# A change to a kernel

A Trainium2 kernel in raw Bass. Each change is traced through the code before it is run; then its result is given, and at the end why.

## The inputs

From the reference program:

~~~python
D_MODEL = 1024
BATCH = 1
SEQ = 256
DEPTH = 2
DEC_BATCH = 8
DEC_SEQ = 1
PAST_LEN = 2048
PAGE_SIZE = 128
MIX_WIDTH = D_MODEL
BRANCH = MIX_WIDTH // 4
S5_CH = 16
S5_GROUPS = BRANCH // S5_CH
S5_STATE = 64
HG_HEADS = 4
HG_DK = BRANCH // HG_HEADS
HG_DV = BRANCH // HG_HEADS
GLA_HEADS = 4
GLA_DK = BRANCH // (2 * GLA_HEADS)
GLA_DV = BRANCH // GLA_HEADS
GLA_LOWRANK = 16
GLA_TAU = 16.0
RET_HEADS = 4
RET_DK = BRANCH // (2 * RET_HEADS)
RET_DV = BRANCH // RET_HEADS
GATED_CHUNK = 16
RET_CHUNK = 64
ROPE_BASE = 10000.0
EPS = 1e-6
SPLIT_WIDTHS = (BRANCH, BRANCH,
                BRANCH, BRANCH, BRANCH, BRANCH,
                GLA_HEADS * GLA_DK, GLA_HEADS * GLA_DK, BRANCH, GLA_LOWRANK, BRANCH,
                RET_HEADS * RET_DK, RET_HEADS * RET_DK, BRANCH, BRANCH)
N_IN = sum(SPLIT_WIDTHS)
kernel_name = 'hybrid_s5_hgrn2_gla_retnet_step'
~~~

The reference program's inputs, by name, type and shape:

~~~text
x_prompt: float32 [1, 256, 1024]
x_sample: float32 [8, 1, 1024]
state_s5_re: float32 [2, 8, 16, 64]
state_s5_im: float32 [2, 8, 16, 64]
state_hgrn: float32 [2, 8, 4, 64, 64]
state_gla: float32 [2, 8, 4, 32, 64]
state_ret: float32 [2, 8, 4, 32, 64]
norm_w: float32 [2, 1024]
final_norm_w: float32 [1024]
w_in: float32 [2, 1024, 3088]
w_out: float32 [2, 1024, 1024]
s5_lam_re: float32 [2, 16, 64]
s5_lam_im: float32 [2, 16, 64]
s5_log_step: float32 [2, 16]
s5_b_re: float32 [2, 16, 64, 16]
s5_b_im: float32 [2, 16, 64, 16]
s5_c_re: float32 [2, 16, 16, 64]
s5_c_im: float32 [2, 16, 16, 64]
s5_d: float32 [2, 256]
s5_w_glu: float32 [2, 256, 256]
hgrn_lb_logits: float32 [2, 256]
hgrn_norm_w: float32 [2, 256]
gla_w_gate_up: float32 [2, 16, 128]
gla_b_gate: float32 [2, 128]
gla_norm_w: float32 [2, 256]
ret_norm_w: float32 [2, 256]
~~~

## The kernel

This version passes the check below. Parts that the changes do not touch are left out, as marked.

~~~python
from contextlib import ExitStack
import numpy as np
import concourse.bass as bass
from concourse import mybir
F32 = mybir.dt.float32
I32 = mybir.dt.int32
F32R = mybir.dt.float32r
ALU = mybir.AluOpType
ACT = mybir.ActivationFunctionType
P = 128
DEPTH = 2
D = 1024
KT = D // P
TP = 256
NS = 8
TT = TP + NS
NCH = 25
NZ = 8
NP = NCH - NZ
BL = 32
NB = TP // BL
NL = 5
SL = 4
SC = TP // SL
S5T = 8
NPW = SL + 1
# ... lines 27 to 38 left out
CHUNKS = [768, 896, 2048, 512, 640, 1536, 1664, 1024, 1152, 1792, 1920, 2320, 2448, 2576, 2704, 0, 128,
          256, 384, 1280, 1408, 2064, 2192, 2832, 2960]
# ... lines 41 to 50 stand in the diff
for _n, _w in _CW:
    CW[_n] = (_at, _at + _w)
# ... lines 53 to 55 left out
def constants():
    p = np.arange(P)
    t = {}
# ... lines 59 to 67 stand in the diff
    for i in p:
        if i % 32 < half:
            rot[i + half, i] = -1.0
# ... lines 71 to 79 stand in the diff
    t["gamma"] = np.exp(lg)[:, None]
    t["mult"] = np.tile(np.concatenate([np.arange(NPW), np.arange(SC)])[None, :], (P, 1))
# ... lines 82 to 94 left out
    for lev in range(NL):
# ... lines 96 to 99 left out
def build(nc, xt, w_in, w_out, par_d, s5m, w_glu, w_up, s5_in, hg_in, gla_in, ret_in, cst, msk,
          y_out, s5p_out, hgp_out, glap_out, retp_out, s5s_out, hgs_out, glas_out, rets_out):
    with ExitStack() as ctx:
        def sb(name, *shape, dt=F32):
            return ctx.enter_context(nc.sbuf_tensor(name, [P, *shape], dt))
        def sem(name):
            return ctx.enter_context(nc.semaphore(name))
# ... lines 107 to 110 left out
        zs = sb("zs", KT, TT)
        h = zs
        parm = sb("parm", Q_END)
# ... lines 114 to 121 stand in the diff
        eb = sb("eb", 3, TT)
# ... lines 123 to 127 left out
        r2 = ke[:, 0:2, :]
# ... lines 129 to 131 left out
        krt = kdr[:, TP:].rearrange("p (b c) -> p b c", b=2)
# ... lines 133 to 146 stand in the diff
        vt = tok[:, 0:12 * P].rearrange("p (b t c) -> p b t c", b=2, t=6)
        ket = tok[:, 12 * P:18 * P].rearrange("p (b t c) -> p b t c", b=2, t=3)
        s3 = sb("s3", 3, NB + 1, 64)
        retf = sb("retf", 64)
# ... lines 151 to 157 stand in the diff
        lbt = sb("lbt", 2, 4)
# ... lines 159 to 163 left out
        sinc, cosc = sb("sinc", S5T, SC), sb("cosc", S5T, SC)
# ... lines 165 to 174 left out
        bb_re, bb_im, bb_t = (lev[:, i * 1024:i * 1024 + 1024].rearrange("p (s j c) -> p s j c", s=S5T, j=SL) for i in range(3))
        ca_re = sb("ca_re", S5T, NPW, 32)
# ... lines 177 to 186 stand in the diff
        s5f = sb("s5f", 2, S5T)
        sv = [lev[:, 512 * i:512 * i + 512] for i in range(4)]
        NY = S5T * (NS + SC)
        yb, yt2 = lev[:, 3072:3072 + NY], lev[:, 3072 + NY:3072 + 2 * NY]
        yg = u
# ... lines 192 to 195 left out
        wk = ctx.enter_context(nc.psum_tensor("wk", [P, 5, 512], F32))
        def c(name):
            return cs[:, CW[name][0]:CW[name][1]]
        x_in = [sem(f"x_in{i}") for i in range(2)]
        par_in, small_in = sem("par_in"), sem("small_in")
        cst_in = [sem(f"cst_in{i}") for i in range(3)]
        w_in_sem = [sem(f"w_slot{i}") for i in range(RING)]
        wup_in, angles_ready = sem("wup_in"), sem("angles_ready")
        wg_in = sem("wg_in")
        s5m_in = [sem(f"s5m_in{i}") for i in range(DEPTH)]
        state_out = sem("state_out")
# ... lines 207 to 212 stand in the diff
        ms_done, proj_done, lrup_done, s5v_done, diag_done, lvl_done, tr_done, kv_done = (
            sem(n) for n in ("ms_done", "proj_done", "lrup_done", "s5v_done", "diag_done", "lvl_done", "tr_done", "kv_done"))
        rot_done, rsc_done, y_done, vb_done, o_done, rst_done, so_done, glu_done = (
            sem(n) for n in ("rot_done", "rsc_done", "y_done", "vb_done", "o_done", "rst_done", "so_done", "glu_done"))
        mean_done, var_done, out_done, gtr_done, kt_done = (
            sem(n) for n in ("mean_done", "var_done", "out_done", "gtr_done", "kt_done"))
        act_step, sq_ready, rstd_ready, chunk_evac, l_ready, k3_ready, eb_ready, lexp_ready, tr_evac = (
            sem(n) for n in ("act_step", "sq_ready", "rstd_ready", "chunk_evac", "l_ready", "k3_ready", "eb_ready", "lexp_ready", "tr_evac"))
        gtr_evac, sin_ready, y_evac, tanh_ready, glu_tanh, osq_ready, ors_ready, lb_act, lb2_act = (
            sem(n) for n in ("gtr_evac", "sin_ready", "y_evac", "tanh_ready", "glu_tanh", "osq_ready", "ors_ready", "lb_act", "lb2_act"))
        dve_step, h_ready, t_ready, ls_ready, b_ready, de_ready, ld_ready, ql_ready, att_ready, lvl_used = (
            sem(n) for n in ("dve_step", "h_ready", "t_ready", "ls_ready", "b_ready", "de_ready", "ld_ready", "ql_ready", "att_ready", "lvl_used"))
        lb_ready, ph_ready, tab_ready, tmat_ready, u_ready, s5v_used, s_ready, ke_ready, qv_ready = (
            sem(n) for n in ("lb_ready", "ph_ready", "tab_ready", "tmat_ready", "u_ready", "s5v_used", "s_ready", "ke_ready", "qv_ready"))
        s3_ready, rqm_ready, attr_ready, kvb_ready, ss_ready, tin_ready, yg_ready, qm_ready, vb_used, ym_ready = (
            sem(n) for n in ("s3_ready", "rqm_ready", "attr_ready", "kvb_ready", "ss_ready", "tin_ready", "yg_ready", "qm_ready", "vb_used", "ym_ready"))
        o_ready, mean_used, mix_ready, out_used, fin_ready, st_ready, lm_ready, zero_ready = (
            sem(n) for n in ("o_ready", "mean_used", "mix_ready", "out_used", "fin_ready", "st_ready", "lm_ready", "zero_ready"))
        pool_step, bb_ready, ca_ready, fs_ready, vd_ready, q4_ready, s5s_part, set_ready = (
            sem(n) for n in ("pool_step", "bb_ready", "ca_ready", "fs_ready", "vd_ready", "q4_ready", "s5s_part", "set_ready"))
        def chain(eng, steps):
            last = [None, {}]
            def step(ins, signal=None):
                s = signal if signal is not None else steps
                n = last[1].get(s.name, 0) + 1
                last[1][s.name] = n
                ins.then_inc(s, 1)
                last[0] = (s, n)
            def settle():
                eng.wait_ge(*last[0])
# ... lines 243 to 245 left out
        def qrt(ap, q):
            return ap[32 * q:32 * q + 32]
# ... lines 248 to 277 left out
        def ring_bank(layer, i):
            return pr[(layer * USES + i) % 3]
# ... lines 280 to 322 left out
        def _(pe):
            use = [0]
            def product(dst, done, operand_ready=None):
                for half in range(2):
# ... lines 327 to 329 left out
                    for n in range(KH):
# ... lines 331 to 333 left out
                        for p, (w, a) in enumerate(((w_hi, a_hi), (w_hi, a_lo), (w_lo, a_hi))):
                            mm = nc.tensor.matmul(dst, w[:, slot, n, :], a[:, k, :],
# ... lines 336 to 343 stand in the diff
                ring_free(pe, layer, i)
                product(ring_bank(layer, i)[:, 0:TT], proj_done,
                        (lambda k: part_ready(pe, 2 * layer, k)) if i == 0 else None)
            def low_rank(layer):
                pe.wait_ge(chunk_evac, layer * NCH + C_LR + 1)
# ... lines 349 to 352 left out
            def s5_turn(layer):
                pe.wait_ge(bb_ready, layer + 1)
                pe.wait_ge(attr_ready, layer + 1)
                for r in range(4):
                    for n in range(4):
                        src = (bb_re, bb_im)[r // 2][:, 4 * (r % 2) + n, :, :]
                        mm = nc.tensor.transpose(wk[:, r, P * n:P * n + P], src.rearrange("p j c -> p (j c)"), c("ident"))
# ... lines 360 to 428 stand in the diff
                    pe.wait_ge(tr_evac, layer * 6 + r)
                else:
                    if layer:
                        pe.wait_ge(o_ready, layer * 4)
                for n, t in enumerate(tiles):
                    mm = nc.tensor.transpose(wk[:, 4, P * n:P * n + P], t, c("ident"))
                mm.then_inc(tr_done, 1)
# ... lines 436 to 441 stand in the diff
                        rows = slice(32 * j, 32 * j + 32)
                        for hd in range(4):
                            t, hh = hd // 2, hd % 2
# ... lines 445 to 447 left out
                        for hd in range(4):
                            mm = nc.tensor.matmul(wk[32 * hd:32 * hd + 32, j, (3 * blk + 2) * 64:(3 * blk + 2) * 64 + 64],
# ... lines 450 to 452 left out
                mm.then_inc(kv_done, 1)
            def rotate(layer):
                pe.wait_ge(chunk_evac, layer * NCH + C_RK + 1)
                pe.wait_ge(lvl_used, layer * NL + 4)
                for n in range(2):
                    mm = nc.tensor.matmul(wk[:, 2 + n, 0:TT], c("rot"), r2[:, n, :], start=True, stop=True)
                mm.then_inc(rot_done, 1)
            def ret_scores(layer):
                pe.wait_ge(rqm_ready, layer + 1)
                pe.wait_ge(s3_ready, layer + 1)
                for hd in range(4):
                    rows = slice(64 * (hd // 2), 64 * (hd // 2) + 64)
                    nc.tensor.matmul(wk[:, hd, 0:TP], r2[rows, 1, 0:P], rqm[rows, hd % 2, 0:TP], start=True, stop=True)
                    mm = nc.tensor.matmul(wk[:, hd, TP:384], r2[rows, 1, P:TP], rqm[rows, hd % 2, P:TP], start=True, stop=True)
                mm.then_inc(rsc_done, 1)
            def sample_v(layer, n):
# ... lines 469 to 477 stand in the diff
                                              start=(t == 0), stop=(t == 1))
                mm.then_inc(vb_done, 1)
            def outputs(layer):
                pe.wait_ge(vb_used, layer + 1)
                pe.wait_ge(lvl_used, layer * NL + NL)
                pe.wait_ge(qm_ready, layer + 1)
                pe.wait_ge(tr_evac, layer * 6 + 6)
                for kind in range(2):
# ... lines 486 to 496 stand in the diff
                                q = qm[:, 4 * kind + 2 * t + hh, BL * b:BL * b + BL]
                                mm = nc.tensor.matmul(wk[rows, kind, TP * t + BL * b:TP * t + BL * b + BL], st, q,
                                                      start=False, stop=(t == 1 and b == NB - 1), skip_group_check=True)
                    mm.then_inc(o_done, 1)
                for t in range(2):
                    for hh in range(2):
                        rows = slice(64 * hh, 64 * hh + 64)
# ... lines 504 to 507 left out
                mm.then_inc(o_done, 1)
# ... lines 509 to 541 left out
                    nc.tensor.matmul(ring_bank(layer, i)[:, 0:TT], c("mean64"), o[:, 4 + t, :], start=True, stop=True)\
# ... lines 543 to 547 left out
                    nc.tensor.matmul(ring_bank(layer, i)[:, 0:TT], c("mean64"), osq[:, t, :], start=True, stop=True)\
# ... lines 549 to 555 left out
            for layer in range(DEPTH):
                mean_square(layer)
                for i in range(NCH):
# ... lines 559 to 566 stand in the diff
                        pe.wait_ge(ke_ready, layer + 1)
# ... lines 568 to 572 left out
                    if i == C_RK:
# ... lines 574 to 579 stand in the diff
                        pe.wait_ge(chunk_evac, layer * NCH + C_RV1 + 1)
# ... lines 581 to 584 left out
                    if i == NP:
# ... lines 586 to 593 stand in the diff
                    if i == NP + 5:
# ... lines 595 to 608 left out
        def _(act):
# ... lines 610 to 634 left out
            def split_weights(chunk):
                if chunk >= DEPTH * (NCH + KT):
                    return
                for j in (2 * chunk, 2 * chunk + 1):
                    act.wait_ge(w_in_sem[j % RING], 16 * (j // RING + 1))
                    half_used(act, j - WSLOTS)
                    step(fn(w_hi[:, j % WSLOTS, :, :], wring[:, j % RING, :, :], ACT.Copy), whi_ready)
            def split_operand(n):
                for k in range(KT):
# ... lines 644 to 647 left out
                    else:
                        act.wait_ge(mix_ready, n // 2 * KT + k + 1)
                        if k == 0:
                            act.wait_ge(proj_done, (n // 2 + 1) * NCH)
                    step(fn(a_hi[:, k, :], zs[:, k, :], ACT.Copy), ahi_ready)
            def evac(layer, i, dst):
                act.wait_ge(proj_done, layer * NCH + i + 1)
                m = dst.shape[0]
                step(fn(dst, ring_bank(layer, i)[0:m, 0:TT], ACT.Copy), chunk_evac)
                split_weights(layer * (NCH + KT) + i + 2)
# ... lines 658 to 663 stand in the diff
                settle()
                step(fn(lbt[:, :, 1], lbt[:, :, 1], ACT.Exp, scale=-1.0))
# ... lines 666 to 691 left out
            def decays(layer):
                act.wait_ge(b_ready, layer + 1)
                step(fn(eb[:, :, :], tl, ACT.Exp), eb_ready)
                act.wait_ge(de_ready, layer + 1)
# ... lines 696 to 702 stand in the diff
                step(fn(dst, wk[:, 4, 0:n] if len(dst.shape) == 2 else
                        wk[:, 4, 0:n].rearrange("p (a b) -> p a b", a=dst.shape[1]) if len(dst.shape) == 3 else
# ... lines 705 to 710 left out
            def silu(layer, i):
                act.wait_ge(proj_done, layer * NCH + i + 1)
# ... lines 713 to 719 left out
            for layer in range(DEPTH):
# ... lines 721 to 731 left out
                    use_logs()
# ... lines 733 to 742 stand in the diff
                level_exp(layer, 0)
# ... lines 744 to 791 left out
        def _(dve):
# ... lines 793 to 912 left out
            def s5_b(layer):
                L = slice(S5T * layer, S5T * layer + S5T)
# ... lines 915 to 928 left out
            def s5_within(layer):
# ... lines 930 to 933 left out
                step(nc.vector.memset(m4[:, :, 0:1], 0.0))
# ... lines 935 to 941 stand in the diff
                    step(stt(out=tmat[:, s, :], in0=c("rev"), scalar=par(Q_S5D + layer * S5T + s), in1=tmat[:, s, :],
                             op0=ALU.mult, op1=ALU.add), tmat_ready if s == S5T - 1 else None)
            def s5_relay(layer):
                dve.wait_ge(chunk_evac, layer * NCH + C_U1 + 1)
                if layer:
                    dve.wait_ge(y_done, layer * 2)
# ... lines 948 to 970 stand in the diff
                settle()
# ... lines 972 to 974 left out
                settle()
# ... lines 976 to 995 stand in the diff
                settle()
# ... lines 997 to 1010 left out
                step(tt(ke[:, :, 0:TP].rearrange("p a (b t) -> p a b t", t=BL),
                        bb[:, :, :, BL - 1:BL].to_broadcast([P, 3, NB, BL]), bb, ALU.subtract), de_ready)
# ... lines 1013 to 1020 stand in the diff
                step(tt(d[:, :, :, 0, :], mid, b[:, :, :, 0, :], ALU.subtract), ld_ready)
            def level_operands(layer, n):
# ... lines 1023 to 1063 stand in the diff
                    dve.wait_ge(stored, layer)
                dve.wait_ge(tr_evac, layer * 6 + 4)
# ... lines 1066 to 1107 left out
                step(tt(fl, fl, kvb, ALU.add), ss_ready)
            def gather_outputs(layer):
# ... lines 1110 to 1116 stand in the diff
                for hd in range(4):
                    step(cp(qrt(retf, hd), qrt(wk, hd)[:, 3, 64 * hd:64 * hd + 64]), st_ready if hd == 3 else None)
                dve.wait_ge(so_done, layer + 1)
                for hh in range(2):
                    rows = slice(64 * hh, 64 * hh + 64)
# ... lines 1122 to 1132 left out
            def s5_back(layer):
# ... lines 1134 to 1136 left out
                yv = yb.rearrange("p (t s k) -> p t s k", t=2, s=4)
# ... lines 1138 to 1145 stand in the diff
                step(stt(out=glu[:, :, :], in0=glu[:, :, :], scalar=1.0, in1=yg[:, :, :], op0=ALU.add, op1=ALU.mult))
# ... lines 1147 to 1161 left out
                lower_parts(2 * layer + 1)
# ... lines 1163 to 1175 stand in the diff
            s5_phases()
            for layer in range(DEPTH):
                scale_x(layer, Q_NORM + layer * KT, h_ready)
                if layer == 0:
                    lower_bounds()
                    dve.wait_ge(cst_in[1], 16)
                gate(layer)
# ... lines 1183 to 1193 stand in the diff
                step(tt(ke[:, :, 0:TP], ke[:, :, 0:TP], k3[:, :, 0:TP], ALU.mult), ke_ready)
# ... lines 1195 to 1213 stand in the diff
                s5_relay(layer)
# ... lines 1215 to 1223 left out
                s5_mix(layer)
# ... lines 1225 to 1230 stand in the diff
            step, settle = chain(pool, pool_step)
            tt, cp = nc.gpsimd.tensor_tensor, nc.gpsimd.tensor_copy
# ... lines 1233 to 1255 left out
            def s5_samples(layer):
                L = slice(S5T * layer, S5T * layer + S5T)
                a_r = are[:, L, 1:2].to_broadcast([P, S5T, NS])
                a_i = aim[:, L, 1:2].to_broadcast([P, S5T, NS])
                s_r, s_i = s5i[:, layer, 0, :, :], s5i[:, layer, 1, :, :]
                if layer == 0:
                    pool.wait_ge(small_in, 48)
                step(tt(s5t[:, 0, :, :], s_r, a_r, ALU.mult))
# ... lines 1264 to 1271 stand in the diff
            def split_weights(last):
                for j in range(split[0], 2 * min(last + 1, DEPTH * (NCH + KT))):
                    pool.wait_ge(whi_ready, j + 1)
                    half_used(pool, j - WSLOTS)
                    step(tt(w_lo[:, j % WSLOTS, :, :], wring[:, j % RING, :, :],
                            w_hi[:, j % WSLOTS, :, :].bitcast(F32), ALU.subtract), wlo_ready)
                    split[0] = j + 1
# ... lines 1279 to 1293 left out
            def sample_gates(layer):
                pool.wait_ge(eb_ready, layer * 2 + 1)
                pool.wait_ge(rqm_ready, layer + 1)
                pool.wait_ge(ss_in[layer], 48)
                step(cp(f4[:, 0:3, :], eb[:, :, TP:TT]))
# ... lines 1299 to 1314 stand in the diff
            split = [0]
            for layer in range(DEPTH):
# ... lines 1317 to 1321 left out
                if layer == 0:
                    for n in range(2):
                        pool.wait_ge(cst_in[n], 16)
# ... lines 1325 to 1367 left out
def layouts(d):
    f = {k: np.ascontiguousarray(a) for k, a in d.items()}
    L = DEPTH
# ... lines 1371 to 1384 left out
    heads = np.stack([f["hgrn_norm_w"].reshape(L, 2, P), f["gla_norm_w"].reshape(L, 2, P),
                      f["ret_norm_w"].reshape(L, 2, P)], 1)
    skip = np.tile(f["s5_d"].reshape(L, S5T, 1, 32), (1, 1, 4, 1))
    step = np.repeat(f["s5_log_step"][:, :, None], 64, 2)
# ... lines 1389 to 1407 left out
def kernel(**inputs):
# ... lines 1409 to 1417 left out
    L = DEPTH
# ... lines 1419 to 1429 left out
~~~

## The check

Each version is built for the chip and then run in the instruction-level simulator with its race detector on. The run must end, and the outputs must be finite and agree with the reference within bounds. A version can fail by a data race, a semaphore race, a deadlock, NaN or inf, wrong values, a read of memory that it has not written, or a refusal by the build. The simulator fills memory that was never written with NaN and refuses most reads of bytes that still belong to an earlier tile. The race detector takes semaphore waits and drains, with what follows from them, as order. Queue order serves between TensorE's matmuls and transposes, except in the row-tile case below; on another engine it does not order a compute instruction's write after an earlier compute instruction's read, whatever the distance. It also counts as data races, when nothing orders them, two engines on one PSUM bank and 32-partition quadrant, reads included; two matmuls from different row tiles of one tiling mode into one bank and quadrant; and two Pool instructions in which different Q7 cores both read or both write the same 16 partitions, the cores being counted from each operand's start partition. A wait on an engine's compute instruction covers its earlier compute instructions. Most reads of SBUF or PSUM bytes last written under another tensor's name are refused, padding included.

## Change 1, to the kernel above

~~~diff
--- before.py
+++ after.py
@@ -41,10 +41,10 @@
 (Q_NORM, Q_FINAL, Q_LOGIT, Q_GLAB, Q_HEADG, Q_S5D, Q_LR, Q_LI, Q_LS, Q_END) = np.cumsum(
     [0, DEPTH * KT, KT, DEPTH * 2, DEPTH, DEPTH * 6, DEPTH * S5T, DEPTH * S5T, DEPTH * S5T,
      DEPTH * S5T]).tolist()
-_CW = [("m64", 2), ("m32", 4), ("m2", 2), ("gamma", 1), ("mult", NPW + SC),
+_CW = [("m64", 2), ("m32", 4), ("m32q", 4), ("m2", 2), ("gamma", 1), ("mult", NPW + SC),
        ("reset", 3 * TT), ("ident", P), ("rot", P),
        ("cos", TT), ("sin", TT), ("kdec", TP), ("decay", 4 * TP),
-       ("mean64", P), ("ones64", P), ("sel_a", P), ("sel_b", P), ("rev", P), ("eye64", 64)]
+       ("pair", P), ("sel_a", P), ("sel_b", P), ("mean64", P), ("rev", P), ("eye64", 64)]
 CST_PARTS = ("m64", "reset", "cos")
 CW = {}
 _at = 0
@@ -59,9 +59,9 @@
     t["ident"] = np.eye(P)
     same64 = (p[:, None] // 64 == p[None, :] // 64)
     t["mean64"] = same64 / 64.0
-    t["ones64"] = same64 * 1.0
-    t["sel_a"] = (p[:, None] // 64 == p[None, :] // 32) * 1.0
-    t["sel_b"] = (p[:, None] // 64 + 2 == p[None, :] // 32) * 1.0
+    t["sel_a"] = (p[:, None] // 64 == p[None, :] // 32) / 64.0
+    t["sel_b"] = (p[:, None] // 64 + 2 == p[None, :] // 32) / 64.0
+    t["pair"] = (p[:, None] // 32 % 2 == p[None, :] // 64) * 1.0
     t["rev"] = ((p[:, None] % 32 == p[None, :] % 32) & (3 - p[:, None] // 32 == p[None, :] // 32)) * 1.0
     half = 16
     rot = np.zeros((P, P))
@@ -71,9 +71,10 @@
         else:
             rot[i - half, i] = 1.0
     t["rot"] = rot
-    t["eye64"] = (p[:, None] % 64 == np.arange(64)[None, :]) * 1.0
+    t["eye64"] = (p[:, None] % 64 == np.arange(64)[None, :]) * 64.0
     t["m64"] = (p[:, None] // 64 == np.arange(2)[None, :]) * 1.0
     t["m32"] = (p[:, None] // 32 == np.arange(4)[None, :]) * 1.0
+    t["m32q"] = t["m32"] * 32 ** -0.5
     t["m2"] = ((p[:, None] // 32) % 2 == np.arange(2)[None, :]) * 1.0
     log_gamma = np.log1p(-np.exp2(-5.0 - np.arange(4)))
     lg = log_gamma[p // 32]
@@ -114,8 +115,8 @@
         cs = sb("cs", CN)
         masks = sb("masks", NL, 64, dt=I32)
         ones_d = sb("ones_d", P)
-        qraw = sb("qraw", TT)
-        qv = sb("qv", 4, TT)
+        qv = sb("qv", 8, TT)
+        q3, qk = zs[:, 0:3, :], zs[:, 3:6, :]
         gates = sb("gates", 6, TT)
         x3, tl = gates[:, 0:3, :], gates[:, 3:6, :]
         k3 = sb("k3", 3, TT)
@@ -133,14 +134,13 @@
         ptmp = kdr[:, 0:S5T // 4 * NPW * 32].rearrange("p (s n c) -> p s n c", s=S5T // 4, n=NPW)
         qm = sb("qm", 8, TP)
         rs = qm[:, :, :].rearrange("p a t -> p (a t)")[:, 0:6 * TT].rearrange("p (a t) -> p a t", a=6)
-        lev = sb("lev", 4224)
-        dl = [lev[:, 768 * i:768 * i + 768].rearrange("p (g t) -> p g t", g=3) for i in range(2)]
-        kl = [lev[:, 1536 + 768 * i:2304 + 768 * i].rearrange("p (g t) -> p g t", g=3) for i in range(2)]
-        ql = [lev[:, 3072 + 512 * i:3584 + 512 * i].rearrange("p (g t) -> p g t", g=4) for i in range(2)]
+        lev = sb("lev", 3 * 3 * TP + 2 * 8 * P)
+        dl = [lev[:, 768 * i:768 * i + 768].rearrange("p (g t) -> p g t", g=3) for i in range(3)]
+        ql = [lev[:, 2304 + 1024 * i:3328 + 1024 * i].rearrange("p (g t) -> p g t", g=8) for i in range(2)]
         kvb = lev[:, 0:2048]
         vd = lev[:, 2048:3072].rearrange("p (g n) -> p g n", g=2)
         osq = lev[:, 2048:2048 + 6 * TT].rearrange("p (g t) -> p g t", g=6)
-        att = sb("att", 2, 4, 2, P)
+        att = sb("att", 2, 8, P)
         attr = gates[:, :, :].rearrange("p a t -> p (a t)")[:, 0:4 * 384].rearrange("p (a t) -> p a t", a=4)
         rt1, rt2 = gates[:, 0:2, :], gates[:, 2:4, :]
         tok = sb("tok", 18 * P)
@@ -151,7 +151,6 @@
         ss = sb("ss", 4, NS, 64)
         f4 = sb("f4", 4, NS)
         k4 = sb("k4", 4, NS)
-        q4 = sb("q4", 4, NS)
         qs_hg = sb("qs_hg", 2, NS, 2)
         qs_gr = sb("qs_gr", 2, NS, 4)
         lbc = sb("lbc", 2, 2, 3)
@@ -177,10 +176,9 @@
         ca_im = sb("ca_im", S5T, NPW, 32)
         gtr = qm[:, :, :].rearrange("p a t -> p (a t)").rearrange("p (n s m) -> p n s m", n=2, s=S5T)
         tmat = sb("tmat", S5T, P)
-        ub = sb("ub", S5T, NS + SC)
-        us0 = sb("us0", S5T, NS)
-        sr = sb("sr", S5T, NS + SC + 1)
-        si = sb("si", S5T, NS + SC + 1)
+        ub = sb("ub", S5T, NS + SC + NS)
+        sr = sb("sr", S5T, SC + NS)
+        si = sb("si", S5T, SC + NS)
         s5i = sb("s5i", DEPTH, 2, S5T, NS)
         s5n = sb("s5n", 2, S5T, NS)
         s5t = sb("s5t", 4, S5T, NS)
@@ -207,6 +205,7 @@
         s5s_used, s5f_ready, r2_used = (sem(n) for n in ("s5s_used", "s5f_ready", "r2_used"))
         ss_in = [sem(f"ss_in{i}") for i in range(DEPTH)]
         out_sem = sem("out_sem")
+        sum_ready, diag_used = sem("sum_ready"), sem("diag_used")
         whi_ready, wlo_ready, half_done = sem("whi_ready"), sem("wlo_ready"), sem("half_done")
         ahi_ready, alo_pool, alo_dve = sem("ahi_ready"), sem("alo_pool"), sem("alo_dve")
         stored = sem("stored")
@@ -336,8 +335,12 @@
                                                   start=(k == 0 and p == 0), stop=(k == KT - 1 and p == 2))
                     mm.then_inc(done if half else half_done, 1)
             def mean_square(n):
+                if n:
+                    pe.wait_ge(sum_ready, n)
+                    nc.tensor.matmul(wk[:, 0, 0:TT], ones_d[:, :], h[:, 0, :], start=True, stop=True).then_inc(ms_done, 1)
+                    return
                 for k in range(KT):
-                    pe.wait_ge(sq_ready, n * KT + k + 1)
+                    pe.wait_ge(sq_ready, k + 1)
                     mm = nc.tensor.matmul(wk[:, 0, 0:TT], ones_d[:, :], h[:, k, :], start=(k == 0), stop=(k == KT - 1))
                 mm.then_inc(ms_done, 1)
             def project(layer, i):
@@ -360,69 +363,60 @@
                     mm.then_inc(gtr_done, 1)
             def s5_response(layer):
                 pe.wait_ge(ca_ready, layer + 1)
-                pe.wait_ge(gtr_evac, layer * 4 + 4)
+                pe.wait_ge(tr_evac, layer * 6 + 6)
                 for s in range(S5T):
                     for n, (b, ca) in enumerate(((bb_re, ca_re), (bb_im, ca_im))):
-                        mm = nc.tensor.matmul(wk[0:32, 2 + s // 4, P * (s % 4):P * (s % 4) + P], b[:, s, 0, :],
+                        mm = nc.tensor.matmul(wk[32 * (s // 4):32 * (s // 4) + 32, 4, P * (s % 4):P * (s % 4) + P], b[:, s, 0, :],
                                               ca[:, s, 0:SL, :].rearrange("p j c -> p (j c)"),
                                               start=(n == 0), stop=(n == 1))
                 mm.then_inc(kt_done, 1)
             def s5_inputs(layer):
                 pe.wait_ge(u_ready, layer + 1)
-                pe.wait_ge(tr_evac, layer * 6 + 6)
+                pe.wait_ge(gtr_evac, layer * 4 + 4)
                 for n in range(2):
                     for s in range(S5T):
-                        nc.tensor.matmul(wk[:, n, SC * s:SC * s + SC], gtr[:, n, s, :], ub[:, s, NS:],
-                                         start=True, stop=True)
-                for n in range(2):
-                    for s in range(S5T):
-                        mm = nc.tensor.matmul(wk[:, 4, 64 * n + NS * s:64 * n + NS * s + NS], gtr[:, n, s, :], us0[:, s, :],
+                        a = (NS + SC) * (s % 4)
+                        mm = nc.tensor.matmul(wk[:, 2 * n + s // 4, a:a + NS + SC], gtr[:, n, s, :], ub[:, s, 0:NS + SC],
                                               start=True, stop=True)
                 mm.then_inc(s5v_done, 1)
             def s5_outputs(layer, n):
                 if n == 0:
                     pe.wait_ge(s_ready, layer + 1)
                 if n == 0:
-                    pe.wait_ge(s5s_used, layer + 1)
+                    pe.wait_ge(tmat_ready, layer + 1)
                 if n:
                     pe.wait_ge(y_evac, layer * 2 + 1)
                 for s in range(4 * n, 4 * n + 4):
                     dst = wk[:, 4, 72 * (s - 4 * n):72 * (s - 4 * n) + 72]
-                    nc.tensor.matmul(dst, tmat[:, s, :], ub[:, s, :], start=True, stop=False)
-                    nc.tensor.matmul(dst, ca_re[:, s, 1:NPW, :].rearrange("p j c -> p (j c)"), sr[:, s, 0:72],
+                    nc.tensor.matmul(dst, tmat[:, s, :], ub[:, s, NS:], start=True, stop=False)
+                    nc.tensor.matmul(dst, ca_re[:, s, 1:NPW, :].rearrange("p j c -> p (j c)"), sr[:, s, :],
                                      start=False, stop=False)
-                    mm = nc.tensor.matmul(dst, ca_im[:, s, 1:NPW, :].rearrange("p j c -> p (j c)"), si[:, s, 0:72],
+                    mm = nc.tensor.matmul(dst, ca_im[:, s, 1:NPW, :].rearrange("p j c -> p (j c)"), si[:, s, :],
                                           start=False, stop=True)
                 mm.then_inc(y_done, 1)
             def diagonal(layer):
                 pe.wait_ge(qv_ready, layer + 1)
+                pe.wait_ge(lvl_used, layer * NL + NL)
                 if layer == 0:
-                    pe.wait_ge(cst_in[1], 16)
                     pe.wait_ge(cst_in[2], 16)
-                    pe.wait_ge(small_in, 48)
-                pe.wait_ge(k3_ready, layer + 1)
-                for blk in range(2):
-                    for g in range(2):
-                        rows = slice(64 * g, 64 * g + 64)
-                        for i in range(4):
-                            mm = nc.tensor.matmul(wk[:, 2 * blk + g, P * i:P * i + P],
-                                                  k3[rows, min(i, 2), P * blk:P * blk + P],
-                                                  qv[rows, i, P * blk:P * blk + P], start=True, stop=True)
+                for t in range(2):
+                    a = slice(TP * t, TP * t + TP)
+                    nc.tensor.matmul(wk[:, 0, a], c("mean64"), qk[:, t, 0:TP], start=True, stop=True)
+                    mm = nc.tensor.matmul(wk[:, 1, a], c("pair")[64 * t:64 * t + 64, :], qk[64 * t:64 * t + 64, 2, 0:TP], start=True, stop=True)
                 mm.then_inc(diag_done, 1)
             def level(layer, n):
                 pe.wait_ge(ql_ready, layer * NL + n + 1)
-                if n < 2:
-                    pe.wait_ge(att_ready, layer * 4 + (2 if n == 0 else 4))
-                else:
+                if n >= 2:
                     pe.wait_ge(lvl_used, layer * NL + n - 1)
-                for g in range(2):
-                    rows = slice(64 * g, 64 * g + 64)
-                    for i in range(4):
-                        for blk in range(2):
-                            a = (2 * i + blk) * 64
-                            mm = nc.tensor.matmul(wk[:, 2 * (n % 2) + g, a:a + 64],
-                                                  kl[n % 2][rows, min(i, 2), P * blk:P * blk + P],
-                                                  ql[n % 2][rows, i, 64 * blk:64 * blk + 64], start=True, stop=True)
+                bank = 2 * (n % 2)
+                for blk in range(2):
+                    S, T = slice(P * blk, P * blk + P), slice(64 * blk, 64 * blk + 64)
+                    for t in range(2):
+                        a = P * (2 * t + blk)
+                        nc.tensor.matmul(wk[:, bank, a:a + P], dl[n % 3][:, t, S], ql[n % 2][:, 2 * t:2 * t + 2, T],
+                                         start=True, stop=True)
+                    mm = nc.tensor.matmul(wk[:, bank + 1, TP * blk:TP * blk + TP], dl[n % 3][:, 2, S], ql[n % 2][:, 4:8, T],
+                                          start=True, stop=True)
                 mm.then_inc(lvl_done, 1)
             def turn(layer, r, tiles):
                 if r:
@@ -436,6 +430,7 @@
             def block_states(layer):
                 pe.wait_ge(tr_evac, layer * 6 + 4)
                 pe.wait_ge(r2_used, layer + 1)
+                pe.wait_ge(diag_used, layer + 1)
                 pe.wait_ge(lvl_used, layer * NL + NL)
                 for blk in range(2):
                     for j in range(4):
@@ -469,9 +464,8 @@
                 pe.wait_ge(vd_ready, layer * 3 + n + 1)
                 if n == 0:
                     pe.wait_ge(s5v_used, layer + 1)
-                    pe.wait_ge(tmat_ready, layer + 1)
                     for t in range(2):
-                        mm = nc.tensor.matmul(wk[:, t, :], c("ones64"), vd[:, t, :], start=True, stop=True)
+                        mm = nc.tensor.matmul(wk[:, t, :], c("mean64"), vd[:, t, :], start=True, stop=True)
                 else:
                     for t in range(2):
                         mm = nc.tensor.matmul(wk[:, 1 + n, :], c(("sel_a", "sel_b")[t]), vd[:, t, :],
@@ -486,11 +480,11 @@
                     for t in range(2):
                         for hh in range(2):
                             rows = slice(64 * hh, 64 * hh + 64)
-                            g, i = (hh, t) if kind == 0 else (t, 2 + hh)
                             vtile = 2 * kind + t
                             for blk in range(2):
                                 nc.tensor.matmul(wk[rows, kind, TP * t + P * blk:TP * t + P * blk + P],
-                                                 vt[:, blk, vtile, rows], att[:, g, i, blk, :],
+                                                 vt[:, blk, vtile, rows],
+                                                 att[:, kind, 4 * t + 2 * blk + hh if kind == 0 else 4 * blk + 2 * t + hh, :],
                                                  start=(t == 0 and blk == 0), stop=False, skip_group_check=True)
                             for b in range(1, NB):
                                 st = s3[:, t if kind == 0 else 2, b, :]
@@ -559,8 +553,6 @@
                     project(layer, i)
                     if i == C_Q0:
                         low_rank(layer)
-                    if i == C_I0:
-                        diagonal(layer)
                     if C_I1 <= i < C_I1 + NL:
                         level(layer, i - C_I1)
                     if i == C_GV0:
@@ -574,6 +566,7 @@
                         turn(layer, 3, [v[:, 2 + t, P * b:P * b + P] for b in range(2) for t in range(2)])
                     if i == C_RV0:
                         rotate(layer)
+                        diagonal(layer)
                     if i == C_RV1:
                         block_states(layer)
                     if i == C_U0:
@@ -586,8 +579,8 @@
                         ret_scores(layer)
                     if i == NP + 1:
                         s5_turn(layer)
+                        s5_response(layer)
                     if i == NP + 2:
-                        s5_response(layer)
                         s5_inputs(layer)
                     if i == NP + 4:
                         sample_v(layer, 0)
@@ -658,6 +651,12 @@
             def sines(s, c):
                 step(fn(s[:, :, :], s[:, :, :], ACT.Sin, scale=TWO_PI))
                 step(fn(c[:, :, :], c[:, :, :], ACT.Sin, scale=TWO_PI), sin_ready)
+            def evac_heads(layer, i, t, heads, masks):
+                act.wait_ge(proj_done, layer * NCH + i + 1)
+                for n in range(heads.shape[1]):
+                    step(fn(heads[:, n, :], ring_bank(layer, i)[:, 0:TT], ACT.Copy, scale=c(masks)[:, n:n + 1]))
+                step(fn(q3[:, t, :], ring_bank(layer, i)[:, 0:TT], ACT.Copy, scale=64.0 if t < 2 else 32 ** -0.5), chunk_evac)
+                split_weights(layer * (NCH + KT) + i + 2)
             def lower_bounds():
                 act.wait_ge(lb_ready, 1)
                 step(fn(lbt[:, :, 1], lbt[:, :, 0], ACT.Abs))
@@ -696,7 +695,7 @@
                 step(fn(ke[:, :, 0:TP], ke[:, :, 0:TP], ACT.Exp), eb_ready)
             def level_exp(layer, n):
                 act.wait_ge(ld_ready, layer * NL + n + 1)
-                step(fn(dl[n % 2], dl[n % 2], ACT.Exp), lexp_ready)
+                step(fn(dl[n % 3], dl[n % 3], ACT.Exp), lexp_ready)
             def turned(layer, r, dst):
                 act.wait_ge(tr_done, layer * 6 + r + 1)
                 n = dst.free_size()
@@ -733,10 +732,10 @@
                 evac(layer, C_F0, x3[:, 0, :])
                 evac(layer, C_F1, x3[:, 1, :])
                 evac(layer, C_LR, lr_t[0:16, :])
-                evac(layer, C_Q0, qv[:, 0, :])
-                evac(layer, C_Q1, qv[:, 1, :])
+                evac_heads(layer, C_Q0, 0, qv[:, 0:2, :], "m64")
+                evac_heads(layer, C_Q1, 1, qv[:, 2:4, :], "m64")
                 gate_logs(layer)
-                evac(layer, C_GQ, qraw[:, :])
+                evac_heads(layer, C_GQ, 2, qv[:, 4:8, :], "m32q")
                 evac(layer, C_GK, k3[:, 2, :])
                 keys(layer)
                 decays(layer)
@@ -935,7 +934,7 @@
                 dve.wait_ge(kt_done, layer + 1)
                 for q in range(4):
                     for half in range(2):
-                        src = wk[0:32, 2 + half, :].rearrange("p (s m) -> p s m", s=4)[:, :, 0:32 * (q + 1)]
+                        src = wk[32 * half:32 * half + 32, 4, :].rearrange("p (s m) -> p s m", s=4)[:, :, 0:32 * (q + 1)]
                         step(cp(qrt(tmat, q)[:, 4 * half:4 * half + 4, 32 * (3 - q):P], src))
                 settle()
                 for s in range(S5T):
@@ -948,23 +947,31 @@
                 for a in range(4):
                     src = qrt(u, a)[:, :, 0:TP].rearrange("p t (k j) -> p t k j", j=SL)
                     for q in range(4):
-                        dst = qrt(ub, q)[:, :, NS:].rearrange("p (t s) k -> p t s k", t=2)[:, :, a, :]
+                        dst = qrt(ub, q)[:, :, NS:NS + SC].rearrange("p (t s) k -> p t s k", t=2)[:, :, a, :]
                         step(cp(dst, src[:, :, :, 3 - q]))
-                    for n, dst in enumerate((qrt(ub, 3)[:, :, 0:NS], qrt(us0, 0)[:, :, :])):
+                    for n, dst in enumerate((qrt(ub, 3)[:, :, NS + SC:], qrt(ub, 0)[:, :, 0:NS])):
                         step(cp(dst.rearrange("p (t s) k -> p t s k", t=2)[:, :, a, :], qrt(u, a)[:, :, TP:TT]),
                              u_ready if a == 3 and n == 1 else None)
             def s5_scan(layer):
                 co, sn = cosc[:, :, :], sinc[:, :, :]
-                vr, vi = (wk[:, n, :].rearrange("p (s k) -> p s k", s=S5T) for n in range(2))
+                inputs = [wk[:, 2 * n:2 * n + 2, 0:4 * (NS + SC)].rearrange("p a (s k) -> p a s k", s=4) for n in range(2)]
+                vr, vi = (z[:, :, :, NS:] for z in inputs)
                 t = [z.rearrange("p (s k) -> p s k", s=S5T) for z in sv]
+                t4 = [z.rearrange("p (a s k) -> p a s k", a=2, s=4) for z in sv]
+                co4, sn4 = (z[:, :, :].rearrange("p (a s) k -> p a s k", a=2) for z in (cosc, sinc))
                 dve.wait_ge(s5v_done, layer + 1)
                 dve.wait_ge(sin_ready, layer + 2)
                 if layer:
                     dve.wait_ge(stored, layer)
-                step(tt(t[0], vr, co, ALU.mult))
-                step(tt(t[1], vi, sn, ALU.mult))
-                step(tt(t[2], vi, co, ALU.mult))
-                step(tt(t[3], vr, sn, ALU.mult), s5v_used)
+                step(tt(t4[0], vr, co4, ALU.mult))
+                step(tt(t4[1], vi, sn4, ALU.mult))
+                step(tt(t4[2], vi, co4, ALU.mult))
+                step(tt(t4[3], vr, sn4, ALU.mult))
+                dve.wait_ge(s5s_part, layer + 1)
+                for n in range(2):
+                    step(tt(s5n[:, n, :, :].rearrange("p (a s) b -> p a s b", a=2),
+                            s5t[:, 2 * n, :, :].rearrange("p (a s) b -> p a s b", a=2),
+                            inputs[n][:, :, :, 0:NS], ALU.add), s5v_used if n else None)
                 settle()
                 step(tt(t[0], t[0], t[1], ALU.add))
                 step(tt(t[2], t[2], t[3], ALU.subtract))
@@ -976,20 +983,15 @@
                 step(tt(t[0], t[1], co, ALU.mult))
                 step(tt(t[2], t[3], sn, ALU.mult))
                 settle()
-                step(tt(sr[:, :, NS + 1:], t[0], t[2], ALU.subtract))
+                step(tt(sr[:, :, 1:SC], t[0][:, :, 0:SC - 1], t[2][:, :, 0:SC - 1], ALU.subtract))
+                step(tt(s5f[:, 0, :], t[0][:, :, SC - 1], t[2][:, :, SC - 1], ALU.subtract))
                 settle()
                 step(tt(t[0], t[1], sn, ALU.mult))
                 step(tt(t[2], t[3], co, ALU.mult))
-                dve.wait_ge(s5s_part, layer + 1)
-                for n in range(2):
-                    step(tt(s5n[:, n, :, :], s5t[:, 2 * n, :, :],
-                            wk[:, 4, 64 * n:64 * n + 64].rearrange("p (s b) -> p s b", s=S5T), ALU.add),
-                         s5s_used if n else None)
-                settle()
-                step(tt(si[:, :, NS + 1:], t[0], t[2], ALU.add), s_ready)
-                settle()
-                for n, s in enumerate((sr, si)):
-                    step(cp(s5f[:, n, :], s[:, :, NS + SC]), s5f_ready if n else None)
+                settle()
+                step(tt(si[:, :, 1:SC], t[0][:, :, 0:SC - 1], t[2][:, :, 0:SC - 1], ALU.add), s_ready)
+                step(tt(s5f[:, 1, :], t[0][:, :, SC - 1], t[2][:, :, SC - 1], ALU.add), s5f_ready)
+                settle()
             def gate(layer):
                 dve.wait_ge(l_ready, layer + 1)
                 step(stt(out=k3[:, 0:2, :], in0=x3[:, 0:2, :], scalar=0.0, in1=tl[:, 0:2, :], op0=ALU.max, op1=ALU.add), t_ready)
@@ -1013,8 +1015,10 @@
             def halves(ap, n):
                 return ap.rearrange("p g (n w h) -> p g n w h", w=2, h=1 << n)
             def level_diff(layer, n):
+                if n >= 3:
+                    dve.wait_ge(lvl_done, layer * NL + n - 2)
                 b = halves(tl[:, :, 0:TP], n)
-                d = halves(dl[n % 2], n)
+                d = halves(dl[n % 3], n)
                 hh = 1 << n
                 mid = b[:, :, :, 0, hh - 1:hh].to_broadcast([P, 3, TP // (2 * hh), hh])
                 step(tt(d[:, :, :, 1, :], b[:, :, :, 1, :], mid, ALU.subtract))
@@ -1023,41 +1027,34 @@
                 dve.wait_ge(lexp_ready, layer * NL + n + 1)
                 if n >= 2:
                     dve.wait_ge(lvl_done, layer * NL + n - 1)
-                d, kk = halves(dl[n % 2], n), halves(k3[:, :, 0:TP], n)
+                d, kk = halves(dl[n % 3], n), halves(k3[:, :, 0:TP], n)
                 qq = halves(qv[:, :, 0:TP], n)
                 dst = ql[n % 2].rearrange("p g (n h) -> p g n h", h=1 << n)
-                step(tt(halves(kl[n % 2], n)[:, :, :, 0, :], kk[:, :, :, 0, :], d[:, :, :, 0, :], ALU.mult))
-                step(tt(dst[:, 0:2], qq[:, 0:2, :, 1, :], d[:, 0:2, :, 1, :], ALU.mult))
-                step(tt(dst[:, 2:4], qq[:, 2:4, :, 1, :],
-                        d[:, 2:3, :, 1, :].to_broadcast([P, 2, TP >> (n + 1), 1 << n]), ALU.mult), ql_ready)
+                step(tt(d[:, :, :, 0, :], kk[:, :, :, 0, :], d[:, :, :, 0, :], ALU.mult))
+                for t, G in enumerate((slice(0, 2), slice(2, 4), slice(4, 8))):
+                    step(tt(dst[:, G], qq[:, G, :, 1, :],
+                            d[:, t:t + 1, :, 1, :].to_broadcast([P, G.stop - G.start, TP >> (n + 1), 1 << n]), ALU.mult),
+                         ql_ready if t == 2 else None)
             def level_scores(layer, n):
                 dve.wait_ge(lvl_done, layer * NL + n + 1)
                 settle()
                 for g in range(2):
-                    out = att[:, g].rearrange("p i b t -> p (i b) t")
-                    out = halves(out, n)[:, :, :, 1, :]
+                    out = halves(att[:, g], n)[:, :, :, 1, :]
                     data = wk[:, 2 * (n % 2) + g, :].rearrange("p (g n h) -> p g n h", g=8, h=1 << n)
                     mk = masks[:, n, :].rearrange("p (n h) -> p n h", h=1 << n).unsqueeze(1).to_broadcast([P, 8, 64 >> n, 1 << n])
                     step(nc.vector.copy_predicated(out, mk, data), lvl_used if g else None)
             def decayed_q(layer):
-                dve.wait_ge(eb_ready, layer * 2 + 1)
                 if layer:
                     dve.wait_ge(ors_ready, layer * 7)
-                for hh in range(2):
-                    step(stt(out=qm[:, hh:4:2, :], in0=eb[:, 0:2, 0:TP], scalar=c("m64")[:, hh:hh + 1], in1=qv[:, 0:2, 0:TP],
-                             op0=ALU.mult, op1=ALU.mult))
-                for hd in range(4):
-                    step(stt(out=qm[:, 4 + hd, :], in0=eb[:, 2, 0:TP], scalar=c("m32")[:, hd:hd + 1], in1=qv[:, 2 + hd % 2, 0:TP],
-                             op0=ALU.mult, op1=ALU.mult), qm_ready if hd == 3 else None)
-            def diagonal_scores(layer):
+                for t, G in enumerate((slice(0, 2), slice(2, 4), slice(4, 8))):
+                    step(tt(qm[:, G, :], qv[:, G, 0:TP], eb[:, t:t + 1, 0:TP].to_broadcast([P, G.stop - G.start, TP]), ALU.mult),
+                         qm_ready if t == 2 else None)
+            def diagonal(layer):
                 dve.wait_ge(diag_done, layer + 1)
-                if layer:
-                    dve.wait_ge(o_done, layer * 3)
-                for blk in range(2):
-                    for g in range(2):
-                        step(tt(att[:, g, :, blk, :], wk[:, 2 * blk + g, :].rearrange("p (i t) -> p i t", i=4),
-                                c("ident").unsqueeze(1).to_broadcast([P, 4, P]), ALU.mult), att_ready)
-                settle()
+                dve.wait_ge(tr_evac, layer * 6 + 4)
+                for kind in range(2):
+                    dst = v[:, 2 * kind:2 * kind + 2, 0:TP]
+                    step(tt(dst, dst, wk[:, kind, :].rearrange("p (t n) -> p t n", t=2), ALU.mult), diag_used if kind else None)
             def carry(layer):
                 dve.wait_ge(kv_done, layer + 1)
                 if layer:
@@ -1110,7 +1107,8 @@
                 dve.wait_ge(vd_ready, layer * 3 + 3)
                 for kind in range(3):
                     dve.wait_ge(o_done, layer * 3 + kind + 1)
-                    step(cp(o[:, 2 * kind:2 * kind + 2, 0:TP], wk[:, kind, :].rearrange("p (t n) -> p t n", t=2)), o_ready)
+                    dst, src = o[:, 2 * kind:2 * kind + 2, 0:TP], wk[:, kind, :].rearrange("p (t n) -> p t n", t=2)
+                    step(tt(dst, src, dst, ALU.add) if kind < 2 else cp(dst, src), o_ready)
                 dve.wait_ge(rst_done, layer + 1)
                 if layer:
                     dve.wait_ge(stored, layer)
@@ -1138,8 +1136,8 @@
                 for a in range(4):
                     for j in range(4):
                         dst = qrt(yg, a)[:, :, 0:TP].rearrange("p t (k j) -> p t k j", j=SL)[:, :, :, j]
-                        step(ts(dst, qrt(yv, j)[:, :, a, NS:], 0.5, None, ALU.mult))
-                    step(ts(qrt(yg, a)[:, :, TP:TT], qrt(yv, 0)[:, :, a, 0:NS], 0.5, None, ALU.mult),
+                        step(ts(dst, qrt(yv, j)[:, :, a, 0:SC], 0.5, None, ALU.mult))
+                    step(ts(qrt(yg, a)[:, :, TP:TT], qrt(yv, 0)[:, :, a, SC:], 0.5, None, ALU.mult),
                          yg_ready if a == 3 else None)
             def s5_mix(layer):
                 dve.wait_ge(glu_tanh, layer + 1)
@@ -1163,13 +1161,16 @@
             def residual(layer, m):
                 dve.wait_ge(out_done, layer * KT + m + 1)
                 step(tt(x[:, m, :], x[:, m, :], ring_bank(layer, NCH + 8 + m)[:, 0:TT], ALU.add), out_used)
+            def sum_squares(layer, m):
+                dve.wait_ge(sq_ready, (layer + 1) * KT + m + 1)
+                settle()
+                step(tt(h[:, 0, :], h[:, 0, :], h[:, m, :], ALU.add), sum_ready if m == KT - 1 else None)
             step(nc.vector.memset(ones_d[:, :], 1.0 / D), zero_ready)
-            step(nc.vector.memset(lev[:, :], 0.0))
             step(nc.vector.memset(ub[:, :, :], 0.0))
-            step(nc.vector.memset(us0[:, :, :], 0.0))
+            step(nc.vector.memset(att[:, :, :], 0.0))
             step(nc.vector.memset(tmat[:, :, :], 0.0))
-            step(nc.vector.memset(sr[:, :, NS:NS + 1], 0.0))
-            step(nc.vector.memset(si[:, :, NS:NS + 1], 0.0))
+            step(nc.vector.memset(sr[:, :, 0:1], 0.0))
+            step(nc.vector.memset(si[:, :, 0:1], 0.0))
             settle()
             dve.wait_ge(par_in, 16)
             dve.wait_ge(cst_in[0], 16)
@@ -1183,11 +1184,10 @@
                 level_diff(layer, 0)
                 if layer == 0:
                     s5_coefficients()
-                dve.wait_ge(chunk_evac, layer * NCH + C_GQ + 1)
-                for n in range(2):
-                    step(ts(qv[:, 2 + n, :], qraw[:, :], c("m2")[:, n:n + 1], 32 ** -0.5, ALU.mult, ALU.mult),
-                         qv_ready if n else None)
                 level_diff(layer, 1)
+                dve.wait_ge(k3_ready, layer + 1)
+                dve.wait_ge(chunk_evac, layer * NCH + C_GK + 1)
+                step(tt(qk[:, :, 0:TP], q3[:, :, 0:TP], k3[:, :, 0:TP], ALU.mult), qv_ready)
                 settle()
                 level_operands(layer, 0)
                 dve.wait_ge(eb_ready, layer * 2 + 2)
@@ -1195,19 +1195,18 @@
                 level_operands(layer, 1)
                 settle()
                 level_diff(layer, 2)
-                level_diff(layer, 3)
                 if layer == 0:
                     dve.wait_ge(small_in, 48)
                     dve.wait_ge(cst_in[2], 16)
-                diagonal_scores(layer)
                 for n in range(NL):
                     level_scores(layer, n)
                     if n + 2 < NL:
                         level_operands(layer, n + 2)
                         settle()
-                    if n == 0:
-                        level_diff(layer, 4)
+                    if n < 2:
+                        level_diff(layer, n + 3)
                 rotary(layer)
+                diagonal(layer)
                 s5_b(layer)
                 carry(layer)
                 s5_chunk_angles(layer)
@@ -1225,6 +1224,9 @@
                 head_mix(layer)
                 for m in range(KT):
                     residual(layer, m)
+                    if m > 1:
+                        sum_squares(layer, m - 1)
+                sum_squares(layer, KT - 1)
             scale_x(DEPTH, Q_FINAL, fin_ready)
         @block.gpsimd
         def _(pool):
@@ -1264,8 +1266,8 @@
                 step(tt(s5t[:, 1, :, :], s_i, a_i, ALU.mult))
                 step(tt(s5t[:, 2, :, :], s_r, a_i, ALU.mult))
                 step(tt(s5t[:, 3, :, :], s_i, a_r, ALU.mult))
-                step(cp(sr[:, :, 0:NS], s_r))
-                step(cp(si[:, :, 0:NS], s_i))
+                step(cp(sr[:, :, SC:], s_r))
+                step(cp(si[:, :, SC:], s_i))
                 settle()
                 step(tt(s5t[:, 0, :, :], s5t[:, 0, :, :], s5t[:, 1, :, :], ALU.subtract))
                 step(tt(s5t[:, 2, :, :], s5t[:, 2, :, :], s5t[:, 3, :, :], ALU.add), s5s_part)
@@ -1299,16 +1301,12 @@
                 step(cp(f4[:, 3, :], c("gamma").to_broadcast([P, NS])))
                 step(cp(k4[:, 0:3, :], k3[:, :, TP:TT]))
                 step(nc.gpsimd.tensor_scalar(k4[:, 3, :], r2[:, 1, TP:TT], 32 ** -0.5, None, ALU.mult))
-                step(cp(q4[:, 0:2, :], qv[:, 0:2, TP:TT]))
-                step(tt(q4[:, 2, :], qv[:, 2, TP:TT], qv[:, 3, TP:TT], ALU.add))
-                step(cp(q4[:, 3, :], r2[:, 0, TP:TT]))
-                settle()
                 for t in range(2):
-                    step(tt(qs_hg[:, t, :, :], q4[:, t, :].unsqueeze(2).to_broadcast([P, NS, 2]),
-                            c("m64").unsqueeze(1).to_broadcast([P, NS, 2]), ALU.mult))
-                for n in range(2):
-                    step(tt(qs_gr[:, n, :, :], q4[:, 2 + n, :].unsqueeze(2).to_broadcast([P, NS, 4]),
-                            c("m32").unsqueeze(1).to_broadcast([P, NS, 4]), ALU.mult), q4_ready if n else None)
+                    step(cp(qs_hg[:, t, :, :], qv[:, 2 * t:2 * t + 2, TP:TT].rearrange("p h b -> p b h")))
+                step(cp(qs_gr[:, 0, :, :], qv[:, 4:8, TP:TT].rearrange("p h b -> p b h")))
+                step(tt(qs_gr[:, 1, :, :], r2[:, 0, TP:TT].unsqueeze(2).to_broadcast([P, NS, 4]),
+                        c("m32").unsqueeze(1).to_broadcast([P, NS, 4]), ALU.mult), q4_ready)
+                settle()
             def decay_sample_state(layer, n):
                 step(tt(ss[:, n, :, :], ss[:, n, :, :], f4[:, n, :].unsqueeze(2).to_broadcast([P, NS, 64]), ALU.mult),
                      fs_ready if n == 3 else None)
~~~

### Trace

1. Hunks in order.
- Constants: `m32q` and `pair` added, `ones64` removed, `sel_a`/`sel_b` divided by 64, `eye64` times 64.
- `qv` grows to 8 rows; `q3`, `qk` alias `zs[:, 0:3]`, `zs[:, 3:6]`; `qraw`, `q4`, `us0`, `kl` go.
- `lev` 4224 to 4352; three `dl`, two `ql` of 1024; `att` is [2, 8, P]; `ub` 80 wide; `sr`, `si` 72 wide.
- Semaphores `sum_ready`, `diag_used`.
- PE: `mean_square`, `s5_response` (bank 4), `s5_inputs` (banks 0-3), `s5_outputs`, `diagonal` (banks 0, 1), `level`, `block_states`, `sample_v`, `outputs`, schedule moves.
- ACT: `evac_heads`, `level_exp`.
- DVE: `s5_within`, `s5_relay`, `s5_scan`, level functions, `decayed_q`, `diagonal`, `gather_outputs`, `sum_squares`, memsets.
- Pool: `s5_samples`, `sample_gates`.

2. Shapes. `lev` = 2304 + 2048 = 4352; `ql[1]` ends at 3328 + 1024 = 4352. `yt2` ends at 3072 + 2·576 = 4224, `osq` at 2048 + 1584 = 3632. `att` holds 2048 elements as before. `qv` gains 4224 bytes a partition, `qraw` returns 1056; the total cannot be formed from the printed lines.

3. Does `q3` in `zs` overwrite live data? `product` reads `a_hi`, `a_lo`, not `zs`. `evac_heads` waits on `proj_done` for chunk 3, after all operand parts were consumed by chunk 0 (`part_ready` at `i == 0`). `h = zs` is one name, so the name rule is met. `qk` is written after `k3_ready` and `chunk_evac >= C_GK + 1`; the signal sits on the last activation of `evac_heads`, which covers the earlier heads. PE reads `qk` behind `qv_ready`.

4. PE `diagonal`, run by hand.
- t=0: `wk[:, 0, 0:256]` from `mean64`, K=128. Then `wk[:, 1, 0:256]` from `c("pair")[0:64, :]` and `qk[0:64, 2, 0:TP]`: K=64, row tile at partition 0, output partitions 0-127.
- t=1: `wk[:, 0, 256:512]`, K=128. Then `wk[:, 1, 256:512]` from `c("pair")[64:128, :]` and `qk[64:128, 2, 0:TP]`: K=64, row tile at partition 64, output partitions 0-127.
The second and fourth matmuls are both 64×128 tiles, from different row tiles, into bank 1, all four quadrants. The columns differ, but the Trainium skill, PSUM page, states that different row tiles may not access one bank at the same time, that software must synchronise them, and that a different address in the same bank and quadrant still collides.

5. What orders those two? The only waits in `diagonal` stand before the loop (`qv_ready`, `lvl_used`, `cst_in[2]`); `mm.then_inc(diag_done, 1)` follows it. Between them lies one K=128 matmul into bank 0, with no wait and no drain. The check grants queue order between TensorE instructions "except across row tiles" and counts two matmuls of one tiling mode from different row tiles into one bank and quadrant as a race. The intervening full-array matmul is neither a semaphore wait nor a drain. The removed `diagonal` and `level` put `rows` g=0 and g=1 into separate banks (`2 * blk + g`, `2 * (n % 2) + g`), so this pairing is new. The pair is unordered under the stated rule, in layer 0, at `i == C_RV0`. One doubt remains: a detector could chain order through the full-array matmul.

6. Does anything fail earlier? Level 0 and 1 lose the `att_ready` wait. Layer 0, n=0 writes banks 0, 1 after `ql_ready >= 1`. Bank 0 held the mean square, read before `scale_x` on DVE; `ql_ready` comes later on DVE. `low_rank` uses a bank not printed; `ql_ready` follows `gate`, which follows `l_ready`. Layer 1 follows layer 0's uses of these banks through `h_ready`. All level matmuls are now K=128 with N=128 or 256, each within one bank.

7. `dl` reuse. n=0,1,2 take slots 0,1,2. n=3 (slot 0) waits `lvl_done >= 1`, n=4 (slot 1) waits `lvl_done >= 2`; PE has then read those slots, and that level followed `ql_ready`, which covers DVE's own reads. `ql[n % 2]` waits `lvl_done >= n - 1`. In `level_operands` the first step writes half 0 of `d`, the next three read half 1: disjoint.

8. The `lev` memset is gone. `dl` is written in both halves by `level_diff`; `ql` is written in all 8 groups. Half 1 of `dl` holds finite decays, masked out by `copy_predicated`. `att` is now zeroed by memset, and `copy_predicated` writes the same masked places in each layer. `att` in layer 1 lost the `o_done` wait, yet `gather_outputs` of layer 0 waits `o_done` earlier on DVE, so the rewrite is ordered.

9. Deadlock at the moved `diagonal`? PE waits `lvl_used >= 5`; DVE issues `level_scores(4)` before `rotary`, needing `lvl_done >= 5`, issued at chunk C_I1 + 4 = 12 or earlier than `block_states`. CHUNKS gives C_I1 = 8, so levels run at i = 8..12, RQ/RK at 11, 12, C_RV0 = 13. Level 4 precedes it. DVE `diagonal` waits `tr_evac >= 4`, which `block_states` already required at i = 14. `block_states` waits `diag_used` before overwriting banks 0, 1. No cycle appears.

10. `s5_response`: s=0..3 write partitions 0-31 of bank 4, s=4..7 partitions 32-63, K=128, after `tr_evac >= 6`. `s5_outputs` waits `tmat_ready` before reusing bank 4. `s5_inputs` waits `gtr_evac >= 4`, writes 4·72 = 288 columns per bank, and `s5_scan` reads exactly 0:288. `sample_v` waits `s5v_used`, now on the last PSUM read. The `s5n` adds have one SBUF and one PSUM input, which is legal. The wait for the `s5n` store is in lines left out.

11. `sum_squares`: m = 1..7 each wait `sq_ready >= (layer+1)·8 + m + 1` (m=7, layer 0: 16), then `settle()`. The read of `h[:, 0]` is covered by that wait for m=1, and by the `settle()` from m=2 on. `sum_ready` reaches 1, then 2, matching `n` = 1, 2.

12. Scales: `q3` times 64 against `mean64` gives a plain sum; `eye64` times 64 cancels `mean64` and `sel`/64. For `pair`, t=0 rows 0-31 map to columns 0-63, rows 32-63 to 64-127, as the heads require.

13. Weighing. Most counts, shapes and other moved accesses close on printed waits. The one open fault is steps 4-5: two K=64 matmuls from row tiles 0 and 64 into PSUM bank 1 with no wait between them, present on every schedule in layer 0. The forecast is a data race reported at the last matmul of PE `diagonal`.

Verdict before the run: it fails with a data race (chance of passing: 27 in 100).

### Result

The version failed with a data race.

~~~text
PsumBankConflict: PSUM bank conflict (core 0): PE WRITE(wk) and the earlier PE WRITE(wk) both use PSUM bank 4, partitions 0-31, and nothing orders them: the earlier instruction is PE instruction #393 and engine PE is only synchronized with PE instructions through #361. PSUM collision: two Tensor Engine matmuls from different row tiles (stationary operands at SBUF partitions 0 and 64, tiling mode 64x128) write the same PSUM bank quadrant (partitions 0-127 and 0-127) without ordering. The PE array runs different row tiles of one tiling mode concurrently; on trn2 this is NRT error 1004 (PSUM_COLLISION) at 4 or more fp32 columns per matmul and silently wrong sums at 1-2 columns.
Prior Instruction I-798 :  PE Matmult out=[dt.float32@wk_set+512:[[2560, 128], [1, 256]]] in=[dt.float32@zs_set+1320:[[2112, 64], [1, 256]], dt.float32@cs_set+2938:[[3642, 64], [1, 128]]] start_tensor_calc=True stop_tensor_calc=True tile_size=(64, 128) tile_position=(0, 0) 
Current Instruction I-800 :  PE Matmult out=[dt.float32@wk_set+768:[[2560, 128], [1, 256]]] in=[dt.float32@zs_set+136488:[[2112, 64], [1, 256]], dt.float32@cs_set+236026:[[3642, 64], [1, 128]]] start_tensor_calc=True stop_tensor_calc=True tile_size=(64, 128) tile_position=(64, 0)  update:S[diag_done]++1
~~~

## Trying a fix

Steps 4 and 5 of the trace found this fault. I-798 and I-800 are the two `pair` matmuls of PE `diagonal`, from row tiles 0 and 64, in `wk[:, 1, :]`. The repair can supply a completion wait between them, and `diag_done` can carry it.

~~~diff
--- before.py
+++ after.py
@@ -403,6 +403,8 @@
                     a = slice(TP * t, TP * t + TP)
                     nc.tensor.matmul(wk[:, 0, a], c("mean64"), qk[:, t, 0:TP], start=True, stop=True)
+                    if t:
+                        pe.wait_ge(diag_done, 2 * layer + 1)
                     mm = nc.tensor.matmul(wk[:, 1, a], c("pair")[64 * t:64 * t + 64, :], qk[64 * t:64 * t + 64, 2, 0:TP], start=True, stop=True)
-                mm.then_inc(diag_done, 1)
+                    mm.then_inc(diag_done, 1)
             def level(layer, n):
                 pe.wait_ge(ql_ready, layer * NL + n + 1)
@@ -1051,5 +1053,5 @@
                          qm_ready if t == 2 else None)
             def diagonal(layer):
-                dve.wait_ge(diag_done, layer + 1)
+                dve.wait_ge(diag_done, 2 * layer + 2)
                 dve.wait_ge(tr_evac, layer * 6 + 4)
                 for kind in range(2):
~~~

The first `pair` matmul raises `diag_done` to 2 * layer + 1, and PE waits for that before it issues the second. The second increment follows that wait, and DVE waits for 2 * layer + 2, so both counts close over two layers. No memory or semaphore is added. A left-out wait on `diag_done` would now be short. The larger risk is a second fault in the many moved accesses, such as a left-out wait on `s5s_used`, which nothing printed increments now. Chance of passing: 71 in 100.

The patched version passed the check.

The run confirms that a `diag_done` wait between the two `pair` matmuls removes the reported race and that the counts close; the patched version was not run on a chip. The patch cures the fault and keeps the whole change. It gives up any overlap of the second `pair` matmul with the first. The forecast's concerns about left-out waits on `diag_done` and `s5s_used` were guesses, and no failure from them appeared.

## Why change 1 failed

The rule is in the message and in the Trainium skill's "PSUM — Partial Sum Buffer": different row tiles of one tiling mode may not write one bank and quadrant at once, and software must order them. The old `diagonal` was protected by `wk[:, 2 * blk + g, ...]`, which gave each row tile banks of its own.

Whether the intervening full-array matmul keeps the two apart on a chip was not tried here.

The trace in hindsight. Steps 4 and 5 decided it and named the pair. The result settles the doubt in step 5: the detector does not chain order through the full-array matmul.

Step 9 inferred C_I1 = 8 and C_RV0 = 13 from `CHUNKS`, whose names are left out. Step 3 assumed C_Q0 is chunk 3. Steps 6 and 10 rested on left-out lines for `low_rank` and the `s5n` store. The patched version keeps those lines and passes in the simulator. No second fault showed.

To carry over. When matmuls of one tiling mode with K below 128 take operand slices that start at different partitions, check that each row tile writes its own PSUM bank or quadrant, or that a wait for the first matmul's completion, or a drain, orders the two. Disjoint columns or an intervening full-array matmul did not satisfy the check here.
